# A change to a kernel

A Trainium2 kernel in Tile. Each change is traced through the code before it is run; then its result is given, and at the end why.

## The inputs

From the reference program:

~~~python
D_MODEL = 1024
BATCH = 1
SEQ = 256
DEPTH = 2
GRID_W = 64
CTX_LEN = 256
N_MIXERS = 2
N_MOD = 6
NORM_EPS = 1e-6
POS_BASE = 10000.0
RNN_WIDTH = 1280
RNN_HEADS = 5
RNN_BLOCK = RNN_WIDTH // RNN_HEADS
CONV_WIDTH = 4
CONV_PAD_LEFT = 2
CONV_PAD_RIGHT = CONV_WIDTH - 1 - CONV_PAD_LEFT
LRU_C = 8.0
LAMBDA_MIN = 0.9
LAMBDA_MAX = 0.999
SGU_WIDTH = 2048
SGU_HEADS = 8
SGU_GROUP = SGU_WIDTH // SGU_HEADS
CHUNK = 128
N_EXPERTS = 64
TOP_K = 8
N_GROUPS = 8
TOPK_GROUPS = 4
EXPERTS_PER_GROUP = N_EXPERTS // N_GROUPS
EXPERT_FF = 256
SHARED_FF = 256
ROUTED_SCALE = 2.5
MOE_BLOCK = 128
kernel_name = 'hybrid_rglru_sgu_moe_dit'
_first_inputs = setup_inputs
_narrow_inputs = setup_inputs
~~~

The reference program's inputs, by name, type and shape:

~~~text
x: float32 [1, 256, 1024]
c: float32 [1, 1024]
ctx: float32 [1, 256, 1024]
c_ctx: float32 [1024]
ada_w: float32 [2, 1024, 6144]
ada_b: float32 [2, 6144]
mix_norm_g: float32 [2, 1024]
ffn_norm_g: float32 [2, 1024]
a_w_in: float32 [1, 1024, 2560]
a_conv_w: float32 [1, 4, 1280]
a_conv_b: float32 [1, 1280]
a_gate_r_w: float32 [1, 2, 5, 256, 256]
a_gate_r_b: float32 [1, 2, 1280]
a_gate_i_w: float32 [1, 2, 5, 256, 256]
a_gate_i_b: float32 [1, 2, 1280]
a_lambda: float32 [1, 2, 1280]
a_w_out: float32 [1, 1280, 1024]
b_w_in: float32 [1, 1024, 4096]
b_ln_g: float32 [1, 2048]
b_ln_b: float32 [1, 2048]
b_w_s: float32 [1, 8, 128, 128]
b_b_s: float32 [1, 8, 128]
b_w_out: float32 [1, 2048, 1024]
router_w: float32 [2, 1024, 64]
router_b: float32 [2, 64]
moe_w_gu: float32 [2, 64, 1024, 512]
moe_w_down: float32 [2, 64, 256, 1024]
shared_w_gu: float32 [2, 1024, 512]
shared_w_down: float32 [2, 256, 1024]
final_norm_g: float32 [1024]
~~~

## The kernel

This version passes the check below. Parts that the changes do not touch are left out, as marked.

~~~python
from collections import deque
from contextlib import ExitStack
import numpy as np
import concourse.bass as bass
import concourse.tile as tile
from concourse import mybir
from concourse.bass import ds
F32 = mybir.dt.float32
F32R = mybir.dt.float32r
BF = mybir.dt.bfloat16
I32 = mybir.dt.int32
AF = mybir.ActivationFunctionType
OP = mybir.AluOpType
AX = mybir.AxisListType
P = 128
D = 1024
KD = 8
T = 256
E = 64
NL = 2
# ... lines 21 to 59 stand in the diff
    out = []
    i = 0
    while i < 4:
        n = 1
        while i + n < 4 and units[i + n] == (units[i][0], units[i][1] + 32 * n):
            n += 1
        w = 4 if (n == 4 and i == 0) else 2 if (n >= 2 and i % 2 == 0) else 1
        out.append((units[i][0], units[i][1], 32 * i, 32 * w))
        i += w
    return out
RK, GROUPS = make_plan()
NG = len(GROUPS)
def batch_tiles():
    seen, out = set(), []
    for b in range(NG // 2):
        new = []
        for g in GROUPS[2 * b:2 * b + 2]:
            n = []
            for q, _ in g:
                if q not in seen:
                    seen.add(q)
                    n.append(q)
            new.append(n)
        out.append([(p, q) for n in new for p in range(2) for q in n] + [(2, q) for n in new for q in n])
    return out
BATCH_TILES = batch_tiles()
COLS = {}
def make_consts():
    parts = []
    def put(name, a):
        o = sum(p.shape[1] for p in parts)
        COLS[name] = (o, a.shape[1])
        parts.append(np.ascontiguousarray(a, dtype=np.float32))
    i = np.arange(P)
    put("ident", np.eye(P))
    put("ltri", (i[:, None] < i[None, :]).astype(np.float32))
# ... lines 96 to 105 stand in the diff
    for g, us in enumerate(GROUPS):
        for n, (q, j) in enumerate(us):
            jc[32 * n:32 * n + 32, g] = j + 1 + np.arange(32)
    put("jcol", jc)
    return np.ascontiguousarray(np.concatenate(parts, axis=1))
CONSTS = make_consts()
def make_pe():
    quarter = D // 4
    omega = 1.0 / (np.float32(10000.0) ** (np.arange(quarter, dtype=np.float32) / np.float32(quarter)))
    omega = omega.astype(np.float32)
    def emb(n):
        p = np.arange(n, dtype=np.float32)[:, None] * omega[None, :]
        return np.concatenate([np.sin(p), np.cos(p)], axis=-1)
# ... lines 119 to 121 left out
    return np.ascontiguousarray(np.concatenate(both, axis=1).astype(np.float32))
def prep(i):
    g = {k: np.asarray(v) for k, v in i.items()}
    def col(a):
# ... lines 126 to 129 left out
    o["c"] = col(g["c"])
    o["cc"] = col(g["c_ctx"])
# ... lines 132 to 135 left out
    o["fin_g"] = col(g["final_norm_g"])
    o["a_in"] = g["a_w_in"].reshape(8, P, 10, 2, P).transpose(2, 1, 3, 0, 4).reshape(10, P, 2048)
    o["a_cw"] = g["a_conv_w"].reshape(4, 10, P).transpose(2, 0, 1)
    o["a_cb"] = col(g["a_conv_b"])
# ... lines 140 to 157 left out
    o["m_gu"] = g["moe_w_gu"].reshape(128, 2, 4, P, 512).transpose(0, 1, 3, 2, 4).reshape(128, 2, P, 2048)
    o["m_dn"] = g["moe_w_down"].reshape(128, 2, P, D).transpose(0, 2, 1, 3).reshape(128, P, 2048)
    o["s_gu"] = g["shared_w_gu"].reshape(2, 8, P, 2, 2, P).transpose(0, 3, 2, 4, 1, 5).reshape(2, 2, P, 2048)
    o["s_dn"] = g["shared_w_down"].reshape(2, 2, P, D).transpose(0, 2, 1, 3).reshape(2, P, 2048)
    o = {k: np.ascontiguousarray(v) for k, v in o.items()}
# ... lines 163 to 165 left out
class Stream:
    def __init__(self, nc):
        self.nc = nc
        self.loads, self.tiles, self.where = [], [], []
        self.slots = deque()
        self.freed, self.base, self.taken = set(), 0, 0
        self.ready = {None}
    def grow(self, pool, name, n):
        self.slots.extend([(pool, name)] * n)
        self.pump()
    def shrink(self, pool):
        assert all(w[0] is not pool for w in self.where[self.base:])
        self.slots = deque(x for x in self.slots if x[0] is not pool)
    def add(self, name, fn, need=None):
        self.loads.append((name, fn, need))
    def pump(self):
        while len(self.tiles) < len(self.loads) and self.slots:
            name, fn, need = self.loads[len(self.tiles)]
            if need not in self.ready:
                break
            w = self.slots.popleft()
            t = w[0].tile([P, 2048], F32, name=w[1])
            self.where.append(w)
            self.tiles.append(t)
            fn(t)
    def take(self, name):
        self.pump()
        n = self.reserve(name)
        return n, self.tile(n)
    def reserve(self, name):
        n = self.taken
        self.taken += 1
        assert self.loads[n][0] == name, (self.loads[n][0], name)
        return n
    def tile(self, n):
        self.pump()
        assert n < len(self.tiles), (n, self.loads[n][0])
        return self.tiles[n]
    def free(self, n):
        self.freed.add(n)
        while self.base in self.freed:
            self.slots.append(self.where[self.base])
            self.base += 1
        self.pump()
def build(nc, tc, a, dbg=None):
    es = ExitStack()
    with es:
        pp = es.enter_context(tc.tile_pool(name="pp", bufs=1))
# ... lines 214 to 219 left out
def _body(nc, tc, a, pp, rp, ps, ps1, dr, dbg):
    V, S, G, PE = nc.vector, nc.scalar, nc.gpsimd, nc.tensor
    st = Stream(nc)
    def mm(out, lhsT, rhs, start, stop):
        PE.matmul(out, lhsT, rhs, start=start, stop=stop, skip_group_check=True)
    def mm3(out, wh, wl, xh, xl, start, stop):
        mm(out, wh, xh, start, False)
        mm(out, wh, xl, False, False)
        mm(out, wl, xh, False, stop)
    def bank(shape=(P, 512)):
        return ps.tile(list(shape), F32, name="b")
    def bcast_row(src, n, off=0):
        return bass.AP(tensor=src.tensor, offset=src.offset + off, ap=[[0, P], [1, n]])
    def dump(name, t):
        if dbg and name in dbg:
            nc.sync.dma_start(dbg[name], t)
    def w(name, ap, need=None, parts=None):
        def fn(t):
            if parts is None:
                nc.sync.dma_start(t[:, :ap.shape[-1]], ap)
            else:
                tv = t.rearrange("p (j g c) -> p j g c", j=2, g=2)
                for o, q in enumerate(parts):
                    nc.sync.dma_start(tv[:, :, o, :], q)
        st.add(name, fn, need)
# ... lines 245 to 249 left out
    for h in range(5):
        for e in ["A", 3, "C", 3, "B", 2]:
            if isinstance(e, str):
                plan0.append((e, h))
# ... lines 254 to 256 left out
    assert nf == len(fillers)
    plan0 += [("O", i) for i in range(4)] + [("Q", 0)]
    for kind, i in plan0:
        if kind == "A":
            w("a_in", a["a_in"][5 + i])
        elif kind == "B":
            w("gate", None, parts=[a["a_gr"][i], a["a_gi"][i]])
        elif kind == "C":
            w("a_in", a["a_in"][i])
        elif kind == "O":
            w("a_out", a["a_o1"][i])
        elif kind == "Q":
            w("a_out", a["a_o2"])
        elif kind == "F":
            l, c, k = fillers[i]
# ... lines 272 to 293 stand in the diff
        w("b_v", a["b_v"][i])
    for i in range(8):
        w("b_u", a["b_u"][i])
    for i in range(8):
        w("b_out", a["b_out"][i])
    ffn_loads(1)
    cst = pp.tile([P, CONSTS.shape[1]], F32, name="cst")
    ccs = pp.tile([P, 2, 8], F32, name="ccs")
    S.dma_start(ccs[:, 0, :], a["c"])
    S.dma_start(ccs[:, 1, :], a["cc"])
    xT = pp.tile([P, 8, T], F32, name="xT")
    def small(name, shape, src):
        t = pp.tile([P] + shape, F32, name=name)
        S.dma_start(t, src)
        return t
    C = {k: cst[:, o:o + n] for k, (o, n) in COLS.items()}
    ident = C["ident"]
    adab = pp.tile([P, 2, 6, 8], F32, name="adab")
    mixg = pp.tile([P, 2, 8], F32, name="mixg")
    onesf = pp.tile([P, P], F32, name="onesf")
    V.memset(onesf, 1.0)
# ... lines 315 to 320 left out
    for v in range(2):
        S.activation(out=stat[:, :, v], in_=ccs[:, v, :], func=AF.Silu)
    mod = pp.tile([P, 2, 6, 8], F32, name="mod")
# ... lines 324 to 327 left out
    rs_d = pp.tile([P, 2, P], F32, name="rs_d")
# ... lines 329 to 331 left out
    def late_small():
        later["ffng"] = small("ffng", [2, 8], a["ffn_g"])
        later["fing"] = small("fing", [8], a["fin_g"])
        later["s2"] = pp.tile([P, 8], F32, name="s2")
# ... lines 336 to 340 left out
        S.activation(out=warm_t, in_=warm_t, func=func)
    ada_ps = {}
    def ada_step(l, c, k, tmp):
# ... lines 344 to 346 left out
        n, t = st.take("ada")
        for j in range(4):
            mm(p[32 * j:32 * j + 32, :], stat[:, k, :], t[:, 512 * j:512 * (j + 1)], k == 0, k == 7)
        st.free(n)
        if k == 7:
            r = tmp.tile([P, 16, 32], F32, name="hf", bufs=4)
            V.transpose(out=r.rearrange("p b r -> p (b r)"), in_=p)
            V.tensor_tensor(out=mod[:, l, 2 * c:2 * c + 2, :], in0=r[:, :, 0].rearrange("p (v k) -> p v k", v=2),
# ... lines 355 to 359 left out
        V.scalar_tensor_tensor(out=out, in0=sc, scalar=1.0, in1=g, op0=OP.add, op1=OP.mult)
    def rsqrt(m, n):
# ... lines 362 to 364 left out
        V.tensor_scalar(out=q.bitcast(I32), in0=m.bitcast(I32), scalar1=1, scalar2=None, op0=OP.logical_shift_right)
        V.tensor_scalar(out=h, in0=m, scalar1=-0.5, scalar2=None, op0=OP.mult)
        V.tensor_scalar(out=y.bitcast(I32), in0=q.bitcast(I32), scalar1=-1, scalar2=0x5F3759DF, op0=OP.mult, op1=OP.add)
        cols = [slice(i, i + 1) for i in range(n)]
        for _ in range(3):
# ... lines 370 to 374 left out
    def rstd_of(p, n, out):
        m = pp.tile([P, n], F32, name=f"rs_m{n}")
        for i in range(n):
            V.scalar_tensor_tensor(out=rs_j, in0=p[:, i * P:(i + 1) * P], scalar=1.0 / D, in1=ident, op0=OP.mult, op1=OP.mult,
                                   accum_out=m[:, i:i + 1])
        y = rsqrt(m, n)
        def spread():
            for i in range(n):
                V.tensor_scalar(out=rs_d[:, i % 2, :], in0=ident, scalar1=y[:, i:i + 1], scalar2=None, op0=OP.mult)
                mm(out[:, i * P:(i + 1) * P], onesf, rs_d[:, i % 2, :], i == 0, True)
        return y, spread
    def splitter(tmp, tiles, eng):
        out = []
        def get(q):
            while len(out) < min(q + 3, 4 * len(tiles)):
                i, c = divmod(len(out), 4)
                t = st.tile(tiles[i])[:, 512 * c:512 * c + 512]
                hi = tmp.tile([P, 512], F32R, name="wh", bufs=4)
                lo = tmp.tile([P, 512], F32R, name="wl", bufs=4)
                S.copy(out=hi, in_=t)
                eng(i, c).tensor_tensor(out=lo, in0=t, in1=hi.bitcast(F32), op=OP.subtract)
                out.append((hi, lo))
                if c == 3:
                    st.free(tiles[i])
# ... lines 399 to 402 left out
    class Tail:
        def __init__(self, tmp, l, gain, router):
            self.tmp, self.l, self.gain, self.router = tmp, l, gain, router
            self.p = ps1.tile([P, 512], F32, name="s")
            self.ss = self.p[:, 256:512]
            self.rt = self.p[:, 0:128].rearrange("p (t e) -> p t e", t=2)
            self.sh = self.p[:, 128:192]
            self.first = True
            self.pend = []
            if router:
                rw = later["rw"]
                s2, rws = later["s2"], later["rws"]
                scale_of(s2, mod[:, l, 4, :], later["ffng"][:, l, :])
                V.tensor_tensor(out=rws, in0=rw[:, l], in1=s2.unsqueeze(2).to_broadcast([P, 8, 64]), op=OP.mult)
                for k in range(8):
                    self._mm(self.sh, mod[:, l, 3, k:k + 1].to_broadcast([P, P]), rw[:, l, k, :], k == 7)
            self._mm(self.ss, onesf, epst, False)
        def _mm(self, out, lhsT, rhs, stop):
            mm(out, lhsT, rhs, self.first, stop)
            self.first = False
# ... lines 423 to 428 stand in the diff
        def flush(self):
            for k, q in self.pend:
                if self.router:
                    for tt in range(2):
                        self._mm(self.rt[:, tt, :], xT[:, k, tt * P:(tt + 1) * P], later["rws"][:, k, :], k == 7)
                self._mm(self.ss, onesf, q, k == 7)
            self.pend = []
    def mixer0():
      with tc.tile_pool(name="m0", bufs=1) as mp, tc.tile_pool(name="m0t", bufs=2) as tp:
# ... lines 438 to 446 left out
        pe = tp.tile([P, 272], F32, name="T", bufs=1)
        cx = tp.tile([P, 8, T], F32, name="I", bufs=1)
        nc.sync.dma_start(pe, a["pe"])
        for t, n in ((xT, "x"), (cx, "ctx")):
# ... lines 451 to 455 left out
        st.grow(rp, "wr", RING)
        for t_, n_ in ((cw, "a_cw"), (cb, "a_cb"), (rb_, "a_rb"), (ib_, "a_ib"), (lam, "a_lam")):
            S.dma_start(t_, a[n_])
        for half, e in ((0, pe[:, :16].rearrange("p (k r) -> p k r", k=4).unsqueeze(3).to_broadcast([P, 4, 4, 64])),
                        (1, pe[:, 16:].rearrange("p (k c) -> p k c", k=4).unsqueeze(2).to_broadcast([P, 4, 4, 64]))):
            xv = xT[:, 4 * half:4 * half + 4, :].rearrange("p k (r c) -> p k r c", r=4)
            V.tensor_tensor(out=xv, in0=xv, in1=e, op=OP.add)
        p = bank()
        qx = tp.tile([P, 8, T], F32, name="us", bufs=1)
        qc = [tp.tile([P, 4, T], F32, name="uc", bufs=2) for _ in range(2)]
        for half, src in ((0, xT), (1, cx)):
            mm(p[:, half * T:(half + 1) * T], onesf, epst, half == 0, False)
            for k in (0, 4):
                q = qc[k // 4] if half else qx[:, k:k + 4]
                S.activation(out=q, in_=src[:, k:k + 4, :], func=AF.Square)
                for i in range(4):
                    mm(p[:, half * T:(half + 1) * T], onesf, q[:, i, :], False, k + i == 7)
        rsb = bank()
        _, spread = rstd_of(p, 4, rsb)
# ... lines 475 to 478 left out
        for half, src, dst in ((0, xT, xn), (1, cx, cx)):
            for k in range(8):
                V.tensor_tensor(out=dst[:, k, :], in0=src[:, k, :], in1=rsb[:, half * T:(half + 1) * T], op=OP.mult)
# ... lines 482 to 485 left out
        s2 = mp.tile([P, 2, 10], F32, name="s2")
        S.activation(out=s0, in_=lam, func=AF.Abs)
        S.activation(out=s0, in_=s0, func=AF.Exp, scale=-1.0)
        V.tensor_scalar(out=s1, in0=s0, scalar1=2.0, scalar2=None, op0=OP.add)
        V.reciprocal(out=s1, in_=s1)
        V.tensor_tensor(out=s0, in0=s0, in1=s1, op=OP.mult)
        V.tensor_tensor(out=s1, in0=s0, in1=s0, op=OP.mult)
        nterm = 9
        V.memset(s2, 1.0 / (2 * nterm + 1))
        for i in range(nterm - 1, -1, -1):
            V.tensor_tensor(out=s2, in0=s2, in1=s1, op=OP.mult)
            V.tensor_scalar(out=s2, in0=s2, scalar1=1.0 / (2 * i + 1), scalar2=None, op0=OP.add)
        V.tensor_tensor(out=s2, in0=s2, in1=s0, op=OP.mult)
        V.tensor_scalar(out=s1, in0=lam, scalar1=0.0, scalar2=-2.0, op0=OP.min, op1=OP.mult)
        V.scalar_tensor_tensor(out=nz, in0=s2, scalar=4.0, in1=s1, op0=OP.mult, op1=OP.add)
        V.tensor_scalar(out=nz2, in0=nz, scalar1=-2.0, scalar2=None, op0=OP.mult)
        for t_ in (rb_, ib_):
            V.tensor_scalar(out=t_, in0=t_, scalar1=0.5, scalar2=None, op0=OP.mult)
        V.tensor_copy(out=identb, in_=ident)
        V.tensor_copy(out=ltrib, in_=C["ltri"])
# ... lines 506 to 509 left out
        scale_of(sx, mod[:, 0, 1, :], mixg[:, 0, :])
        scale_of(sc, modc[:, 1, :], mixg[:, 0, :])
        def split_eng(i, c):
            kind, j = plan0[users[i]]
            return G if kind in "ACO" or (kind == "B" and c < 2) else V
        users = [i for i, e in enumerate(plan0) if e[0] != "F"]
        base = st.taken
        wq = splitter(tp, [base + i for i in users], split_eng)
        wq(1)
        for k in range(8):
            for half, src, s_, b_ in ((0, xn, sx, mod[:, 0, 0, :]), (1, cx, sc, modc[:, 0, :])):
                S.activation(out=h0[:, 0, k, half * T:(half + 1) * T], in_=src[:, k, :], func=AF.Identity,
                             scale=s_[:, k:k + 1], bias=b_[:, k:k + 1])
        def h_low(k, f):
            (G if k % 3 == 2 else V).tensor_tensor(out=h0[:, 1, k, :], in0=f.rearrange("p s t -> p (s t)"),
                                                   in1=h0[:, 0, k, :].bitcast(F32), op=OP.subtract)
        fs = []
        for k in range(8):
            f = tp.tile([P, 2, T], F32, name="hf", bufs=4)
            for half, src, s_, b_ in ((0, xn, sx, mod[:, 0, 0, :]), (1, cx, sc, modc[:, 0, :])):
                V.tensor_scalar(out=f[:, half], in0=src[:, k, :], scalar1=s_[:, k:k + 1], scalar2=b_[:, k:k + 1], op0=OP.mult, op1=OP.add)
            fs.append(f)
# ... lines 532 to 535 left out
        def A(h, q):
# ... lines 537 to 539 left out
            def conv(i, p):
# ... lines 541 to 543 left out
                S.activation(out=o, in_=pv, func=AF.Identity, scale=cw[:, 2, ft:ft + 1], bias=cb[:, ft:ft + 1])
# ... lines 545 to 548 left out
                S.copy(out=us[:, 0, i, :], in_=of)
                G.tensor_tensor(out=us[:, 1, i, :], in0=of, in1=us[:, 0, i, :].bitcast(F32), op=OP.subtract)
            ps_ = [bank(), bank()]
# ... lines 552 to 559 left out
        def B(h, q):
            uc, us = ucs.pop(h)
            ta = tp.tile([P, 2, 2, 512], F32, name="T", bufs=1)
# ... lines 563 to 565 left out
            for jt in range(2):
                ft = 2 * h + jt
                for g in range(2):
                    for d in range(2):
                        p = bank()
                        for k in range(2):
                            mm3(p, *cut(wq(q + 2 * jt + g), 2 * d + k), us[:, 0, k, :], us[:, 1, k, :], k == 0, k == 1)
                        S.activation(out=(ta, ti)[g][:, jt, d, :], in_=p, func=AF.Tanh, scale=0.5, bias=(rb_, ib_)[g][:, d, ft:ft + 1])
                for d in range(2):
                    n1, n2 = nz[:, d, ft:ft + 1], nz2[:, d, ft:ft + 1]
                    S.activation(out=te[:, jt, d, :], in_=ta[:, jt, d, :], func=AF.Tanh, scale=n1, bias=n1)
                    S.activation(out=ta[:, jt, d, :], in_=ta[:, jt, d, :], func=AF.Exp, scale=n2, bias=n2)
                uv = uc[:, jt].rearrange("p s t -> p (s t)").unsqueeze(1).to_broadcast([P, 2, 512])
# ... lines 579 to 582 left out
            held.append(lambda: B_end(h, y, ta, te, ti))
        def B_end(h, y, ta, te, ti):
            S.activation(out=te, in_=te, func=AF.Sqrt, scale=-0.25)
# ... lines 586 to 598 left out
            if h < 4:
                done.append(h)
            else:
                gated(h)
        def Cg(i, q):
            p = bank()
# ... lines 605 to 610 left out
        held, done = [], []
        def release():
            while held:
                held.pop()()
        def gated(h):
            yv, gv = ys.pop(h), gs.pop(h)
            hi, lo = (z[:, 2 * h:2 * h + 2, :] for z in (zh, zl))
            V.tensor_tensor(out=yv, in0=yv, in1=gv, op=OP.mult)
            (G if h < 4 else V).tensor_copy(out=hi, in_=yv)
            (G if h < 4 else V).tensor_tensor(out=lo, in0=yv, in1=hi.bitcast(F32), op=OP.subtract)
        def O(i, q):
            ob[i] = bank()
# ... lines 623 to 628 left out
        def Q(_, q):
# ... lines 630 to 639 left out
        for i, (kind, j) in enumerate(plan0):
            if kind == "F":
# ... lines 642 to 645 left out
            if kind == "O" and j == 0:
                tail = Tail(tp, 0, mod[:, 0, 2, :], True)
                warm(AF.Silu)
            n = st.reserve({"A": "a_in", "C": "a_in", "B": "gate", "O": "a_out", "Q": "a_out"}[kind])
            {"A": A, "B": B, "C": Cg, "O": O, "Q": Q}[kind](j, 4 * users.index(n - base))
            if kind == "C":
                if j == 1:
                    late_small()
                while done:
                    gated(done.pop())
        tail.flush()
        return tail
    def mixer1(tail):
      rsb = bank()
      rstd_of(tail.ss, 2, rsb)[1]()
      with tc.tile_pool(name="m1", bufs=1) as mp, tc.tile_pool(name="m1t", bufs=2) as tp:
# ... lines 662 to 665 left out
        scale_of(s_, mod[:, 1, 1, :], mixg[:, 1, :])
        f = u.rearrange("p a (k t) -> p (a k) t", t=T)
        def low(k):
            V.scalar_tensor_tensor(out=h1[:, 1, k, :], in0=f[:, k, :], scalar=mod[:, 1, 0, k:k + 1],
                                   in1=h1[:, 0, k, :].bitcast(F32), op0=OP.add, op1=OP.subtract)
        for k in range(8):
            V.scalar_tensor_tensor(out=f[:, k, :], in0=xT[:, k, :], scalar=s_[:, k:k + 1], in1=rsb[:, :T], op0=OP.mult, op1=OP.mult)
            S.activation(out=h1[:, 0, k, :], in_=f[:, k, :], func=AF.Identity, bias=mod[:, 1, 0, k:k + 1])
# ... lines 674 to 681 left out
        base = st.taken
        names = ["b_v"] * 8 + ["b_u"] * 8 + ["b_out"] * 8
        assert [st.reserve(n) for n in names] == list(range(base, base + 24))
        wq = splitter(tp, list(range(base, base + 24)), lambda i, c: V)
# ... lines 686 to 690 left out
        def proj(c, dst, after):
            pb = [bank(), bank()]
            for k in range(8):
                wts = wq(8 * c + k)
                for tt in range(2):
                    mm3(pb[tt], *(h1[:, x, k, tt * P:(tt + 1) * P] for x in range(2)), *wts, k == 0, k == 7)
            for tt in range(2):
                o = dst[:, tt, 512 * (c % 4):512 * (c % 4) + 512]
                S.activation(out=o, in_=pb[tt], func=AF.Gelu_apprx_tanh)
# ... lines 700 to 702 left out
        for tt in range(2):
            V.bn_aggr(out=mv[:, tt, :], in_=bst[:, tt].rearrange("p c s -> p (c s)"))
        V.tensor_scalar(out=vr, in0=mv[:, :, 1], scalar1=EPS, scalar2=None, op0=OP.add)
        rv = rsqrt(vr, 2)
        def ln_chunk(c):
            cs = slice(512 * c, 512 * c + 512)
# ... lines 709 to 712 left out
            for tt in range(2):
                o = v[:, tt, cs]
                V.tensor_scalar(out=o, in0=o, scalar1=mv[:, tt, 0:1], scalar2=rv[:, tt:tt + 1], op0=OP.subtract, op1=OP.mult)
                G.tensor_tensor(out=o, in0=o, in1=lg, op=OP.mult)
                G.tensor_tensor(out=o, in0=o, in1=lb, op=OP.add)
# ... lines 718 to 722 left out
        def spatial(c, tt):
            p = bank()
            for i in range(2):
                g = 2 * c + i
                mm(p[:, 256 * i:256 * i + 256], ws[:, g, :], v[:, tt, 256 * g:256 * g + 256], i == 0, True)
# ... lines 728 to 733 left out
        def turn(c, tt, z):
            p = bank()
            for j in range(4):
                PE.transpose(p[:, j * P:(j + 1) * P], z[:, j * P:(j + 1) * P], ident)
            pv = p.rearrange("p (j t) -> p j t", j=4)
            hi = zh[:, 4 * c:4 * c + 4, tt * P:(tt + 1) * P]
            S.copy(out=hi, in_=pv)
            V.tensor_tensor(out=zl[:, 4 * c:4 * c + 4, tt * P:(tt + 1) * P], in0=pv, in1=hi.bitcast(F32), op=OP.subtract)
        pend = []
        for c in range(4):
            for tt in range(2):
                pend.append((c, tt, spatial(c, tt)))
                if len(pend) > 2:
                    turn(*pend.pop(0))
        for x in pend:
            turn(*x)
        warm(AF.Silu)
        tl = Tail(tp, 1, mod[:, 1, 2, :], True)
        for dt in range(8):
            p = bank()
            for f in range(16):
                mm3(p[:, :T], *cut(wq(64 + 4 * dt + f // 4), f % 4), zh[:, f, :], zl[:, f, :], f == 0, f == 15)
            tl.flush()
            tl.add(dt, p[:, :T])
        tl.flush()
        return tl
    def moe(l, tail):
      rsb = bank()
      rstd, spread = rstd_of(tail.ss, 2, rsb)
      with tc.tile_pool(name=f"e{l}", bufs=1) as mp, tc.tile_pool(name=f"e{l}t", bufs=2) as tp:
        rb, s2 = later["rb"], later["s2"]
        csh = mp.tile([P, 64], F32, name="csh")
        V.tensor_copy(out=csh, in_=tail.sh)
        sc = mp.tile([P, 2, 64], F32, name="sc")
        for tt in range(2):
            V.scalar_tensor_tensor(out=sc[:, tt, :], in0=tail.rt[:, tt, :], scalar=rstd[:, tt:tt + 1], in1=csh, op0=OP.mult, op1=OP.add)
# ... lines 770 to 800 stand in the diff
        for tt in range(2):
            for g in range(8):
                V.max(out=gm[:, tt, g, :], in_=sel[:, tt, 8 * g:8 * g + 8])
        gs = mp.tile([P, 2, 8], F32, name="gs")
        V.tensor_tensor(out=gs, in0=gm[:, :, :, 0], in1=gm[:, :, :, 1], op=OP.add)
        m8 = mp.tile([P, 2, 8], F32, name="m8")
        for tt in range(2):
# ... lines 808 to 810 left out
        for tt in range(2):
            V.match_replace(out=kp[:, tt, :], in_to_replace=m8[:, tt, :], in_values=gs[:, tt, :], imm_value=-3e38)
        V.tensor_scalar(out=kp, in0=kp, scalar1=-2e38, scalar2=None, op0=OP.is_le)
        neg = mp.tile([P, 2, 8], F32, name="neg")
        V.tensor_scalar(out=neg, in0=kp, scalar1=1e30, scalar2=-1e30, op0=OP.mult, op1=OP.add)
        selv = sel.rearrange("p t (g e) -> p (t g) e", g=8)
        V.tensor_tensor(out=selv, in0=selv, in1=kp.rearrange("p t g -> p (t g)").unsqueeze(2).to_broadcast([P, 16, 8]), op=OP.mult)
        V.tensor_tensor(out=selv, in0=selv, in1=neg.rearrange("p t g -> p (t g)").unsqueeze(2).to_broadcast([P, 16, 8]), op=OP.add)
        m8b = mp.tile([P, 2, 8], F32, name="m8b")
        mk = mp.tile([P, 2, 64], F32, name="mk")
        for tt in range(2):
            V.max(out=m8b[:, tt, :], in_=sel[:, tt, :])
            V.match_replace(out=mk[:, tt, :], in_to_replace=m8b[:, tt, :], in_values=sel[:, tt, :], imm_value=-3e38)
# ... lines 824 to 831 stand in the diff
        for tt in range(2):
            mm(ncol, mb[:, tt].rearrange("p c e -> p (c e)"), onesb[:, 0:1], tt == 0, tt == 1)
        for tt in range(2):
            mm(nrow, onesb, mb[:, tt, 0, :], False, tt == 1)
        mm(pos[:, 0, :], ltrib, mb[:, 0, 0, :], False, True)
        mm(pos[:, 1, :], ltrib, mb[:, 1, 0, :], False, False)
        mm(pos[:, 1, :], onesb, mb[:, 0, 0, :], False, True)
        ag = mp.tile([P, 2, 128], F32, name="ag")
        gsum = mp.tile([P, 2], F32, name="gsum")
        nc_ = mp.tile([P, 1], F32, name="nc_")
        kc = mp.tile([P, 1], F32, name="kc")
        V.tensor_scalar(out=kc, in0=ncol, scalar1=64.0, scalar2=C["kcol"], op0=OP.mult, op1=OP.add)
        kr = mp.tile([P, 64], F32, name="kr")
        V.scalar_tensor_tensor(out=kr, in0=nrow, scalar=64.0, in1=C["krow"], op0=OP.mult, op1=OP.add)
        junk = mp.tile([P, 128], F32, name="junk")
        rank = mp.tile([P, 1], F32, name="rank")
# ... lines 848 to 854 stand in the diff
        V.tensor_scalar(out=order, in0=po[0:1, 0:64], scalar1=float(64 * l), scalar2=None, op0=OP.add)
        orders[l] = order
        st.ready.add(("order", l))
        V.tensor_copy(out=nc_, in_=ncol)
        V.scalar_tensor_tensor(out=ag[:, :, 0:64], in0=pos, scalar=1.0, in1=mk, op0=OP.add, op1=OP.mult)
        for tt in range(2):
            V.scalar_tensor_tensor(out=ag[:, tt, 64:], in0=sc[:, tt, :], scalar=1.0, in1=mk[:, tt, :],
                                   op0=OP.mult, op1=OP.mult, accum_out=gsum[:, tt:tt + 1])
        V.reciprocal(out=gsum, in_=gsum)
# ... lines 864 to 870 stand in the diff
        agt = mp.tile([P, T], F32, name="agt")
        V.tensor_copy(out=agt, in_=pt[:, :T])
        cape = mp.tile([P, 1], F32, name="cape")
# ... lines 874 to 880 stand in the diff
        V.tensor_copy(out=aqt, in_=p1[:, :T])
        for tt in range(2):
# ... lines 883 to 890 stand in the diff
        V.tensor_copy(out=flag, in_=pf[0:1, 0:1])
        xt = mp.tile([P, 2, 2, D], F32R, name="xt")
        for tt in range(2):
            for half in range(2):
                p = bank()
                for k in range(4):
                    PE.transpose(p[:, k * P:(k + 1) * P], hT[:, 4 * half + k, tt * P:(tt + 1) * P], ident)
                hi = xt[:, 0, tt, 512 * half:512 * half + 512]
                S.copy(out=hi, in_=p)
                V.tensor_tensor(out=xt[:, 1, tt, 512 * half:512 * half + 512], in0=p, in1=hi.bitcast(F32), op=OP.subtract)
        Ss, STs, xgs, gts = {}, {}, {}, {}
        def build_s(b):
            s = tp.tile([P, 2, 256], F32R, name="S", bufs=3)
            Ss[b] = s
            for i in range(2):
                for q, j, o, wd in runs(GROUPS[2 * b + i]):
                    for tt in range(2):
                        G.tensor_scalar(out=s[:, tt, i * P + o:i * P + o + wd], in0=C["iota1"][:, j:j + wd],
                                        scalar1=agq[:, tt, q:q + 1], scalar2=None, op0=OP.is_equal)
        def gather(b, half):
            if half == 0:
                xgs[b] = tp.tile([P, 8, 256], F32, name="xg", bufs=2)
            xg, s = xgs[b], Ss[b]
            for d2 in range(2 * half, 2 * half + 2):
                p = bank()
                for i in range(2):
                    for n in range(4):
                        mm(p[:, 256 * i:256 * i + 256], xt[:, n // 2, n % 2, (2 * d2 + i) * P:(2 * d2 + i + 1) * P], s[:, n % 2, :], n == 0, n == 3)
                o = xg[:, 2 * d2:2 * d2 + 2, :].rearrange("p a s -> p (a s)")
                if d2 % 2:
                    S.copy(out=o, in_=p)
                else:
                    V.tensor_copy(out=o, in_=p)
        def slot_side(g):
            s = Ss[g // 2]
            p = bank()
            rr = runs(GROUPS[g])
            for q, j, o, wd in rr:
                mm(p[o:o + wd, :T], identb[:, q:q + 1].to_broadcast([P, wd]), aqt, True, True)
# ... lines 930 to 932 left out
            p = bank()
            for q, j, o, wd in rr:
                for tt in range(2):
                    mm(p[o:o + wd, 0:1], s[:, tt, (g % 2) * P + o:(g % 2) * P + o + wd].bitcast(F32), agq[:, tt, 64 + q:65 + q], tt == 0, tt == 1)
# ... lines 937 to 941 left out
        for g, us in enumerate(GROUPS):
            for q, _ in us:
                last_use[q] = g
        hts, ys = {}, {}
        def take_batch(b):
            for part, q in BATCH_TILES[b]:
                wt.setdefault(q, [None] * 3)[part] = st.reserve(f"m{part}")
        def gate_up(g):
            xg = xgs[g // 2]
            b0 = (g % 2) * P
            p = bank()
            rr = runs(GROUPS[g])
            for k in range(8):
                for q, j, o, wd in rr:
                    mm(p[o:o + wd, :], xg[:, k, b0 + o:b0 + o + wd], st.tile(wt[q][k // 4])[:, 512 * (k % 4):512 * (k % 4) + 512], k == 0, k == 7)
                if k % 4 == 3:
                    for q in sorted({u[0] for u in GROUPS[g]}):
                        if last_use[q] == g:
                            st.free(wt[q][k // 4])
            h = tp.tile([P, 256], F32, name="h", bufs=3)
            S.activation(out=h, in_=p[:, :256], func=AF.Silu)
            V.tensor_tensor(out=h, in0=h, in1=p[:, 256:], op=OP.mult)
            hts[g] = h
        def flip(g):
            h = hts[g]
            p = bank()
            for k in range(2):
                PE.transpose(p[:, k * P:(k + 1) * P], h[:, k * P:(k + 1) * P], ident)
            o = tp.tile([P, 2, P], F32, name="ht", bufs=3)
            S.copy(out=o, in_=p[:, :256].rearrange("p (k s) -> p k s", k=2))
            hts[g] = o
        def down(g):
            o_ = hts.pop(g)
            rr = runs(GROUPS[g])
            y = tp.tile([P, 2, D], F32R, name="Y", bufs=2)
            for c in range(2):
                p = bank()
                for k in range(2):
                    for q, j, o, wd in rr:
                        mm(p[o:o + wd, :], o_[:, k, o:o + wd], st.tile(wt[q][2])[:, 1024 * k + 512 * c:1024 * k + 512 * c + 512], k == 0, k == 1)
                hi = y[:, 0, 512 * c:512 * c + 512]
                S.activation(out=hi, in_=p, func=AF.Copy, scale=gts[g])
# ... lines 984 to 986 left out
            for q in sorted({u[0] for u in GROUPS[g]}):
                if last_use[q] == g:
                    st.free(wt[q][2])
        def scatter(b):
            for d2 in range(4):
                p = bank()
                for i in range(2):
# ... lines 994 to 1019 stand in the diff
                build_s(b + 1)
            take_batch(b)
            gate_up(g0)
            slot_side(g0)
            slot_side(g1)
            if b:
                scatter(b - 1)
            gate_up(g1)
            flip(g0)
            if b + 1 < NB:
                gather(b + 1, 0)
            down(g0)
            flip(g1)
            if b + 1 < NB:
# ... lines 1034 to 1040 stand in the diff
            mm(pg[0:64, :T], ident[:, 64:128], agt, True, True)
            lgt = tp.tile([P, T], F32, name="h", bufs=3)
            V.tensor_scalar(out=lgt[0:64, :], in0=agt[0:64, :], scalar1=cape[0:64, :], scalar2=None, op0=OP.is_gt)
            V.tensor_tensor(out=lgt[0:64, :], in0=lgt[0:64, :], in1=pg[0:64, :T], op=OP.mult)
# ... lines 1045 to 1063 stand in the diff
                        p = bank()
                        for k in range(8):
                            mm(p[:, :T], ws_[k // 4][:, 512 * (k % 4) + f * P:512 * (k % 4) + f * P + P], hT[:, k, :], k == 0, k == 7)
                        pq.append(p)
                    S.activation(out=hh[:, j, :], in_=pq[0][:, :T], func=AF.Silu)
                    V.tensor_tensor(out=hh[:, j, :], in0=hh[:, j, :], in1=pq[1][:, :T], op=OP.mult)
                    V.tensor_tensor(out=hh[:, j, :], in0=hh[:, j, :], in1=gr, op=OP.mult)
                ws_.append(tp.tile([P, 2048], F32, name="xg", bufs=2))
                nc.sync.dma_start(ws_[2], a["m_dn"][ds(r + 64 * l, 1)].rearrange("o p f -> (o p) f"))
                for dt in range(8):
# ... lines 1074 to 1087 stand in the diff
        dump("x1", xT)
        tail = mixer1(tail)
        dump("x2", xT)
        tail = moe(1, tail)
        st.shrink(rx)
    with tc.tile_pool(name="fin", bufs=1) as tp:
        rsb = bank()
        rstd_of(tail.ss, 2, rsb)[1]()
        o = tp.tile([P, 8, T], F32, name="o")
        for k in range(8):
            V.scalar_tensor_tensor(out=o[:, k, :], in0=xT[:, k, :], scalar=later["fing"][:, k:k + 1], in1=rsb[:, :T],
# ... lines 1099 to 1101 left out
    assert st.taken == len(st.loads)
def kernel(**inputs):
# ... lines 1104 to 1107 left out
    aps = {k: nc.dram_tensor("in_" + k, v.shape, mybir.dt.from_np(v.dtype), kind="ExternalInput").ap()
           for k, v in arrays.items()}
    aps["out"] = nc.dram_tensor("out", (P, 8, T), F32, kind="ExternalOutput").ap()
    with tile.TileContext(nc) as tc:
        build(nc, tc, aps)
    r = run_bass_kernel_spmd(nc, [{"in_" + k: v for k, v in arrays.items()}], core_ids=[0])
    o = r.results[0]["out"]
    return np.ascontiguousarray(o.transpose(2, 1, 0).reshape(1, T, D))
~~~

## The check

Each version is built for the chip and then run in the instruction-level simulator with its race detector on. The run must end, and the outputs must be finite and agree with the reference within bounds. A version can fail by a data race, a semaphore race, a deadlock, NaN or inf, wrong values, a read of memory that it has not written, or a refusal by the build. The simulator fills memory that was never written with NaN and refuses most reads of bytes that still belong to an earlier tile. Tile gives a tile its slot at its first write; tiles of one tag take their slots in the order in which the code first writes them, while other ready work may be reordered; a deadlock over slots is found when the kernel is built.

## Change 1, to the kernel above

~~~diff
--- before.py
+++ after.py
@@ -21,39 +21,27 @@
 EPS = 1e-6
 RING = 8
 EXTRA = 3
-UNITS = [8, 6, 6, 6, 5] + [4] * 4 + [3] * 4 + [2] * 18 + [1] * 33
+NAT = 3
+UNITS = [0, 6, 6, 5, 5] + [4] * 4 + [3] * 5 + [2] * 20 + [1] * 27 + [0] * NAT
+KINDS = {"a": (6, 1, 1), "b": (5, 3), "c": (4, 2, 1, 1), "d": (3, 1, 2, 1, 1), "e": (2, 2, 2, 1, 1), "f": (2, 2, 2, 2)}
+BATCHES = "bdacedcecadbcef"
 def make_plan():
     by = {}
     for r, u in enumerate(UNITS):
         by.setdefault(u, []).append(r)
-    def one(u):
-        r = by[u].pop(0)
-        return [(r, 32 * i) for i in range(u)]
-    def batch(kind):
-        if kind == 1:
-            return [one(8)]
-        if kind == 2:
-            return [one(5), one(3)]
-        if kind == 3:
-            return [one(6), one(1), one(1)]
-        if kind == 4:
-            return [one(4), one(2), one(1), one(1)]
-        if kind == 6:
-            return [one(2), one(1), one(1), one(2), one(1), one(1)]
-        if kind == 50:
-            return [one(3), one(1), one(2), one(1), one(1)]
-        return [one(2), one(2), one(2), one(1), one(1)]
+    order = [0]
     groups = []
-    for kind in [1, 50, 3, 5, 4, 6, 2, 50, 4, 3, 5, 4, 50, 3, 4, 5]:
-        units = [u for x in batch(kind) for u in x]
+    for kind in BATCHES:
+        units = []
+        for u in KINDS[kind]:
+            r = by[u].pop(0)
+            order.append(r)
+            units += [(r, 32 * i) for i in range(u)]
         assert len(units) == 8
         groups += [units[:4], units[4:]]
-    assert not any(by.values())
-    order = []
-    for g in groups:
-        for r, _ in g:
-            if r not in order:
-                order.append(r)
+    assert not any(v for u, v in by.items() if u)
+    order += list(range(E - NAT, E))
+    assert sorted(order) == list(range(E))
     pos = {r: q for q, r in enumerate(order)}
     return order, [[(pos[r], j) for r, j in g] for g in groups]
 def runs(units):
@@ -96,10 +84,11 @@
     put("blk", (i[:, None] // 64 == i[None, :] // 64).astype(np.float32))
     put("iota1", np.broadcast_to(np.arange(1, 257), (P, 256)))
     put("rk", np.broadcast_to(np.array(RK + RK), (P, 128)))
-    caps = np.array([32 * UNITS[r] for r in RK])
+    caps = np.array([32 * UNITS[r] or T for r in RK])
     put("cap", np.broadcast_to(caps, (P, 64)))
-    put("krow", np.broadcast_to(63 - np.arange(64), (P, 64)))
-    put("kcol", (63 - i % 64)[:, None])
+    key = 63 - np.arange(64) - 32768 * (np.arange(64) < NAT)
+    put("krow", np.broadcast_to(key, (P, 64)))
+    put("kcol", key[i % 64][:, None])
     put("ecol", (i % 64)[:, None])
     put("eps", np.full((P, 1), EPS))
     jc = np.zeros((P, NG))
@@ -272,22 +261,26 @@
             w("ada", a["ada_w"][l, c, k])
     orders = {}
     def moe_loads(l):
-        for b in range(NG // 2):
-            for part, q in BATCH_TILES[b]:
-                def fn(t, q=q, part=part, l=l):
-                    if part == 0:
-                        orders[l, q] = nc.sync.value_load(orders[l][0:1, q:q + 1], min_val=64 * l, max_val=64 * l + 63)
-                    e = orders[l, q]
-                    if part < 2:
-                        src = a["m_gu"][ds(e, 1), part]
-                    else:
-                        src = a["m_dn"][ds(e, 1)]
-                    nc.sync.dma_start(t, src.rearrange("o p f -> (o p) f"))
-                st.add(f"m{part}", fn, ("order", l))
+        for part, q in [(0, 0), (1, 0), (2, 0)] + [x for b in BATCH_TILES for x in b]:
+            def fn(t, q=q, part=part, l=l):
+                if part == 0:
+                    orders[l, q] = nc.sync.value_load(orders[l][0:1, q:q + 1], min_val=64 * l, max_val=64 * l + 63)
+                e = orders[l, q]
+                if part < 2:
+                    src = a["m_gu"][ds(e, 1), part]
+                else:
+                    src = a["m_dn"][ds(e, 1)]
+                nc.sync.dma_start(t, src.rearrange("o p f -> (o p) f"))
+            st.add(f"m{part}", fn, ("order", l))
     def ffn_loads(l):
         for i in range(2):
             w("s_gu", a["s_gu"][l, i])
+        for e in range(NAT):
+            for i in range(2):
+                w("n_gu", a["m_gu"][64 * l + e, i])
         w("s_dn", a["s_dn"][l])
+        for e in range(NAT):
+            w("n_dn", a["m_dn"][64 * l + e])
         moe_loads(l)
     ffn_loads(0)
     for i in range(8):
@@ -423,6 +416,8 @@
         def add(self, dt, y):
             V.scalar_tensor_tensor(out=xT[:, dt, :], in0=y, scalar=self.gain[:, dt:dt + 1], in1=xT[:, dt, :],
                                    op0=OP.mult, op1=OP.add)
+            self.square(dt)
+        def square(self, dt):
             q = self.tmp.tile([P, T], F32, name="gl", bufs=2)
             S.activation(out=q, in_=xT[:, dt, :], func=AF.Square)
             self.pend.append((dt, q))
@@ -770,31 +765,61 @@
         S.activation(out=sc, in_=sc, func=AF.Tanh, scale=0.5)
         spread()
         V.tensor_scalar(out=sc, in0=sc, scalar1=0.5, scalar2=0.5, op0=OP.mult, op1=OP.add)
-        rkeep = mp.tile([P, 2], F32, name="rkeep")
         rsc = mp.tile([P, T], F32, name="rsc")
         S.copy(out=rsc, in_=rsb[:, :T])
         hT = tp.tile([P, 8, T], F32, name="Y", bufs=2)
-        def make_h(t, r):
-            for k in range(8):
-                G.tensor_tensor(out=t[:, k, :], in0=xT[:, k, :], in1=r, op=OP.mult)
-                S.activation(out=t[:, k, :], in_=t[:, k, :], func=AF.Identity, scale=s2[:, k:k + 1], bias=mod[:, l, 3, k:k + 1])
-        make_h(hT, rsc)
+        for k in range(8):
+            G.tensor_tensor(out=hT[:, k, :], in0=xT[:, k, :], in1=rsc, op=OP.mult)
+            S.activation(out=hT[:, k, :], in_=hT[:, k, :], func=AF.Identity, scale=s2[:, k:k + 1], bias=mod[:, l, 3, k:k + 1])
         dump(f"hf{l}", hT)
-        acc = mp.tile([P, 8, T], F32, name="acc")
-        hs = mp.tile([P, 2, T], F32, name="hs")
-        sn = [st.take("s_gu"), st.take("s_gu")]
-        sv = [t.rearrange("p (f k c) -> p f k c", f=2, k=8) for _, t in sn]
-        shp = {}
-        def shared(j, k0, k1):
-            if k0 == 0:
-                shp[j] = [bank(), bank()]
-            for k in range(k0, k1):
-                for x in range(2):
-                    mm(shp[j][x][:, :T], sv[x][:, j, k, :], hT[:, k, :], k == 0, k == 7)
-            if k1 == 8:
-                S.activation(out=hs[:, j, :], in_=shp[j][0][:, :T], func=AF.Silu)
-        def shared_mul(j):
-            V.tensor_tensor(out=hs[:, j, :], in0=hs[:, j, :], in1=shp[j][1][:, :T], op=OP.mult)
+        def into_x(d, y):
+            V.scalar_tensor_tensor(out=xT[:, d, :], in0=y, scalar=mod[:, l, 5, d:d + 1], in1=xT[:, d, :], op0=OP.mult, op1=OP.add)
+        ups = deque()
+        hs = mp.tile([P, NAT + 2, 2, T], F32, name="hs")
+        def dense(n, wt_of, done):
+            def step(j, k0, p):
+                if k0 == 0:
+                    p += [bank(), bank()]
+                for k in range(k0, k0 + 2):
+                    for x in range(2):
+                        mm(p[x][:, :T], wt_of(x, j, k), hT[:, k, :], k == 0, k == 7)
+                if k0 == 6:
+                    S.activation(out=hs[:, n, j, :], in_=p[0][:, :T], func=AF.Silu)
+                    ups.insert(min(1, len(ups)), lambda: V.tensor_tensor(out=hs[:, n, j, :], in0=hs[:, n, j, :], in1=p[1][:, :T], op=OP.mult))
+                    if j:
+                        done()
+            for j in range(2):
+                p = []
+                ups.extend([lambda j=j, k0=k0, p=p: step(j, k0, p) for k0 in range(0, 8, 2)])
+        def up(n=1):
+            for _ in range(n):
+                if ups:
+                    ups.popleft()()
+        def expert(n, names):
+            ns = [st.reserve(x) for x in names]
+            dense(n, lambda x, j, k: st.tile(ns[k // 4])[:, 512 * (k % 4) + 256 * x + 128 * j:512 * (k % 4) + 256 * x + 128 * j + 128],
+                  lambda: [st.free(i) for i in ns])
+        sn = [st.reserve("s_gu") for _ in range(2)]
+        dense(0, lambda x, j, k: st.tile(sn[x])[:, 1024 * j + 128 * k:1024 * j + 128 * k + 128], lambda: [st.free(i) for i in sn])
+        for e in range(NAT):
+            expert(1 + e, ["n_gu"] * 2)
+        def gate_row(n, col):
+            p = bank()
+            mm(p[:, :T], col.to_broadcast([P, P]), agt, True, True)
+            V.tensor_tensor(out=hs[:, n], in0=hs[:, n], in1=p[:, :T].unsqueeze(1).to_broadcast([P, 2, T]), op=OP.mult)
+        def dense_down(first, ns):
+            for d2 in range(4):
+                p = bank()
+                for i in range(2):
+                    d = 2 * d2 + i
+                    for m, n in enumerate(ns):
+                        for k in range(2):
+                            mm(p[:, 256 * i:256 * i + 256], st.tile(n)[:, 1024 * k + d * P:1024 * k + d * P + P], hs[:, first + m, k, :],
+                               m == 0 and k == 0, m == len(ns) - 1 and k == 1)
+                for i in range(2):
+                    into_x(2 * d2 + i, p[:, 256 * i:256 * i + 256])
+            for n in ns:
+                st.free(n)
         sel = mp.tile([P, 2, 64], F32, name="sel")
         V.tensor_tensor(out=sel, in0=sc, in1=rb[:, l, :].unsqueeze(1).to_broadcast([P, 2, 64]), op=OP.add)
         gm = mp.tile([P, 2, 8, 8], F32, name="gm")
@@ -824,8 +849,7 @@
         V.tensor_scalar(out=mk, in0=mk, scalar1=-2e38, scalar2=None, op0=OP.is_le)
         mb = mp.tile([P, 2, 2, 64], BF, name="mb")
         V.tensor_copy(out=mb, in_=mk.unsqueeze(2).to_broadcast([P, 2, 2, 64]))
-        V.tensor_copy(out=rkeep, in_=rstd)
-        shared(0, 0, 4)
+        up(2)
         pc = bank()
         pos = pc[:, 0:128].rearrange("p (t e) -> p t e", t=2)
         nrow, ncol = pc[:, 128:192], pc[:, 192:193]
@@ -848,7 +872,7 @@
         V.scalar_tensor_tensor(out=junk[:, :64], in0=kr, scalar=kc, in1=onesf[:, :64], op0=OP.is_gt, op1=OP.mult, accum_out=rank)
         pb = mp.tile([P, 128], F32, name="pb")
         V.scalar_tensor_tensor(out=pb, in0=C["rk"], scalar=rank, in1=C["blk"], op0=OP.is_equal, op1=OP.mult)
-        shared(0, 4, 6)
+        up()
         po = bank()
         mm(po[0:1, 0:64], C["ecol"][0:64, :], pb[0:64, 0:64], True, True)
         order = mp.tile([1, 64], I32, name="order")
@@ -864,7 +888,7 @@
         for tt in range(2):
             V.tensor_scalar(out=ag[:, tt, 64:], in0=ag[:, tt, 64:], scalar1=gsum[:, tt:tt + 1], scalar2=2.5, op0=OP.mult, op1=OP.mult)
         dump(f"ag{l}", ag)
-        shared(0, 6, 8)
+        up(2)
         pt = bank()
         for tt in range(2):
             PE.transpose(pt[:, tt * P:(tt + 1) * P], ag[:, tt, :], ident)
@@ -874,7 +898,7 @@
         V.scalar_tensor_tensor(out=junk[:, :64], in0=pb[:, :64], scalar=1.0, in1=C["cap"], op0=OP.mult, op1=OP.mult, accum_out=cape)
         over = mp.tile([P, 1], F32, name="over")
         V.tensor_tensor(out=over, in0=nc_, in1=cape, op=OP.is_gt)
-        shared(1, 0, 2)
+        up()
         p1, p2 = bank(), bank()
         mm(p1[:, :T], pb, agt, True, True)
         aqt = mp.tile([P, T], BF, name="aqt")
@@ -883,8 +907,7 @@
             mm(p2[:, tt * P:(tt + 1) * P], agt[:, tt * P:(tt + 1) * P], pb, tt == 0, True)
         agq = mp.tile([P, 2, 128], F32, name="agq")
         V.tensor_copy(out=agq, in_=p2[:, :T].rearrange("p (t q) -> p t q", t=2))
-        shared_mul(0)
-        shared(1, 2, 4)
+        up()
         pf = bank()
         mm(pf[0:1, 0:1], over[0:64, :], onesf[0:64, 0:1], True, True)
         flag = mp.tile([1, 1], I32, name="flag")
@@ -994,26 +1017,22 @@
                     for n in range(4):
                         g = 2 * b + n // 2
                         mm(p[:, 256 * i:256 * i + 256], ys[g][:, n % 2, (2 * d2 + i) * P:(2 * d2 + i + 1) * P], STs[g], n == 0, n == 3)
-                av = acc[:, 2 * d2:2 * d2 + 2, :].rearrange("p a t -> p (a t)")
-                V.tensor_tensor(out=av, in0=av, in1=p, op=OP.add)
+                for i in range(2):
+                    into_x(2 * d2 + i, p[:, 256 * i:256 * i + 256])
         NB = NG // 2
         build_s(0)
-        shared(1, 4, 8)
-        shared_mul(1)
-        for n, _ in sn:
-            st.free(n)
+        up(4)
         gather(0, 0)
         gather(0, 1)
-        n, t = st.take("s_dn")
-        tv = t.rearrange("p (k d) -> p k d", k=2)
-        for d2 in range(4):
-            p = bank()
-            for i in range(2):
-                for k in range(2):
-                    mm(p[:, 256 * i:256 * i + 256], tv[:, k, (2 * d2 + i) * P:(2 * d2 + i + 1) * P], hs[:, k, :], k == 0, k == 1)
-            S.copy(out=acc[:, 2 * d2:2 * d2 + 2, :].rearrange("p a t -> p (a t)"), in_=p)
-        st.free(n)
-        dump(f"sh{l}", acc)
+        up(1 << 10)
+        for e in range(NAT):
+            gate_row(1 + e, ident[:, 64 + e:65 + e])
+        dense_down(0, [st.reserve("s_dn")] + [st.reserve("n_dn") for _ in range(NAT)])
+        expert(NAT + 1, ["m0", "m1"])
+        up(1 << 10)
+        gate_row(NAT + 1, pb[:, 64:65])
+        dense_down(NAT + 1, [st.reserve("m2")])
+        dump(f"sh{l}", xT)
         for b in range(NB):
             g0, g1 = 2 * b, 2 * b + 1
             if b + 1 < NB:
@@ -1034,7 +1053,6 @@
                 gather(b + 1, 1)
             down(g1)
         scatter(NB - 1)
-        dump(f"acc{l}", acc)
         fv = nc.values_load(flag[0:1, 0:1], min_val=0, max_val=64)
         with tc.If(fv > 0):
             pg = bank()
@@ -1045,19 +1063,22 @@
             scr = dr.tile([64, T], F32, name=f"scr{l}")
             nc.sync.dma_start(scr, lgt[0:64, :])
             hT = tp.tile([P, 8, T], F32, name="Y", bufs=2)
-            rs2 = bank()
-            for i in range(2):
-                V.tensor_scalar(out=rs_d[:, i, :], in0=ident, scalar1=rkeep[:, i:i + 1], scalar2=None, op0=OP.mult)
-                mm(rs2[:, i * P:(i + 1) * P], onesf, rs_d[:, i, :], i == 0, True)
-            V.tensor_copy(out=rsc, in_=rs2[:, :T])
-            make_h(hT, rsc)
+            for tt in range(2):
+                for half in range(2):
+                    c = slice(512 * half, 512 * half + 512)
+                    z = tp.tile([P, 512], F32, name="xg", bufs=2)
+                    V.tensor_tensor(out=z, in0=xt[:, 0, tt, c].bitcast(F32), in1=xt[:, 1, tt, c].bitcast(F32), op=OP.add)
+                    p = bank()
+                    for k in range(4):
+                        PE.transpose(p[:, k * P:(k + 1) * P], z[:, k * P:(k + 1) * P], ident)
+                    V.tensor_copy(out=hT[:, 4 * half:4 * half + 4, tt * P:(tt + 1) * P], in_=p.rearrange("p (k t) -> p k t", k=4))
             with tc.For_i(0, E, 1) as r:
                 ws_ = [tp.tile([P, 2048], F32, name="xg", bufs=2) for _ in range(2)]
                 for i in range(2):
                     nc.sync.dma_start(ws_[i], a["m_gu"][ds(r + 64 * l, 1), i].rearrange("o p f -> (o p) f"))
                 gr = tp.tile([P, T], F32, name="h", bufs=3)
                 nc.sync.dma_start(gr, scr[ds(r, 1), :].to_broadcast([P, T]))
-                hh = tp.tile([P, 2, T], F32, name="hh", bufs=1)
+                hh = hs[:, 0]
                 for j in range(2):
                     pq = []
                     for f in (j, 2 + j):
@@ -1074,14 +1095,13 @@
                     p = bank()
                     for k in range(2):
                         mm(p[:, :T], ws_[2][:, 1024 * k + dt * P:1024 * k + dt * P + P], hh[:, k, :], k == 0, k == 1)
-                    V.tensor_tensor(out=acc[:, dt, :], in0=acc[:, dt, :], in1=p[:, :T], op=OP.add)
-        tl = Tail(tp, l, mod[:, l, 5, :], False)
+                    into_x(dt, p[:, :T])
+        tl = Tail(tp, l, None, False)
         for dt in range(8):
-            tl.add(dt, acc[:, dt, :])
+            tl.square(dt)
             tl.flush()
         return tl
     tail = mixer0()
-    dump("x0", xT)
     with tc.tile_pool(name="rx", bufs=EXTRA) as rx:
         st.grow(rx, "wx", EXTRA)
         tail = moe(0, tail)
~~~

### Trace

1. Hunks in order.
- Plan: `NAT = 3`, new `UNITS`, `KINDS`, `BATCHES`; `order` starts with rank 0 and ends with ranks 61 to 63; NG becomes 30.
- Constants: `caps` is T for zero-unit ranks; `krow` and `kcol` drop by 32768 for experts 0 to 2.
- Loads: three q=0 tiles precede the batches; six `n_gu` and three `n_dn` tiles are new.
- `Tail.square` is split out.
- `moe` head: `acc`, `rkeep`, `make_h` go; `hs` is [P,5,2,256]; `into_x`, `ups`, `dense`, `gate_row`, `dense_down` are new (PSUM tag "b", xT).
- `shared` calls become `up` calls.
- `scatter` writes xT; the dense down passes are new.
- If block: hT is rebuilt from `xt` through tag "xg"; `hh = hs[:, 0]`.
- The final `Tail` only squares.

2. Plan counts. `UNITS` has 5+4+5+20+27+3 = 64 entries and 22+16+15+40+27 = 120 units, which is 15 batches of 8. `BATCHES` holds a:2, b:2, c:4, d:2, e:4, f:1. Sixes 2, fives 2, fours 4, threes 2+2 = 4, twos 4+2+12+4 = 22, ones 4+8+6+8 = 26. `UNITS` lists five threes, twenty twos and 27 ones, so the letters need recounting.

3. Recount by position: b,d,a,c,e,d,c,e,c,a,d,b,c,e,f. That gives d:3 and e:3, correcting step 2. Threes 2+3 = 5, twos 4+3+9+4 = 20, ones 4+8+9+6 = 27. Both asserts hold. In kind d the two-unit expert sits at positions 4 and 5, an even offset in the second group.

4. Ranks. `kc = 64*count + key`. Counts are at most 256, so a native key is at most 16384+63−32768 = −16321, below every other key (at least 0). Experts 0 to 2 therefore take ranks 61 to 63, at q = 61 to 63, absent from `GROUPS`. All values are exact in fp32. Caps for q = 0, 61, 62, 63 are `0 or T` = 256, and `is_gt` on a count of at most 256 is false, so the If path adds nothing twice for them.

5. Reserve order against load order. Loads: s_gu×2, n_gu×6, s_dn, n_dn×3, m0, m1, m2, batches. Reserves: `sn`, three `expert(1 + e, ["n_gu"] * 2)`, s_dn, n_dn×3, `["m0", "m1"]`, `"m2"`, `take_batch`. The name assert in `reserve` holds.

6. The `ups` queue. It starts with 32 steps. `up(2)` runs k0 = 0, 2; `up()` runs 4; `up(2)` runs 6, which inserts the multiply at index 1, then j=1 k0=0; `up()` runs multiply (0,0); `up()` runs j=1 k0=2. `up(4)` runs 4, 6 (with `done()`), expert 1 j=0 k0=0, multiply (0,1). At the last step the queue is empty, `min(1, 0)` = 0, and the multiply runs next inside `up(1 << 10)`. Each lambda binds `j` and `p` as arguments of `step`.

7. Do enough PSUM slots exist? After `up(4)`, expert 1's pair is open across the eight `xt` banks' successors in `gather`, which need one more slot at a time. Earlier, `rsb` was released by `S.copy(out=rsc...)`. At `p1, p2`, pair (0,0) has one bank pending its multiply and pair (0,1) is open: three plus `p1`, `p2` plus `pt`, whose reader `agt` precedes. The old code held the same point with `shared(1, 0, 2)` before `shared_mul(0)`, also three. The `bufs` of `ps` is in lines left out; the peak here is five live banks.

8. Stream slots. RING + EXTRA = 11. At `moe` entry all mixer tiles are freed, and the 11 slots take s_gu×2, n_gu×6, s_dn, n_dn×2. The third n_dn loads once `done()` frees s_gu. `dense_down(0, …)` holds four tiles at once, well below 11. The m tiles wait on `("order", l)`, added before the frees; `pump` then traces `value_load` after `order` is written. No tile is asked for before it exists, and each freed slot's readers are already traced.

9. Weight indices. `m_gu` part k//4 holds 4 blocks of 512; the If path uses `f * P` with f in (j, 2+j), equal to `256 * x + 128 * j`. `s_gu` as (f k c) gives `1024 * j + 128 * k`. Down tiles use `1024 * k + d * P`, maximum 1024+896+128 = 2048.

10. Gates. `agt` rows 64+e hold expert e's gate per token, zero when unselected. `ident[:, 64 + e]` broadcast selects that row on all partitions. `pb[p, 64]` is `rk[64] == rank` times `blk`; `rk[64] = RK[0] = 0`, and `blk` keeps partitions 64 to 127, so it selects the gate row of the rank-0 expert, the same one `order[0]` loads. `rank` is valid on the upper half because `mb` duplicates the mask and `kcol` uses `i % 64`. A broadcast stationary operand appears already in `Tail`, in fp32.

11. Accumulation in `dense_down`. Group i=0 finishes all eight matmuls before i=1 starts. The Trainium skill, "PSUM — Partial Sum Buffer", states that a first matmul clears bits, not data, so columns 0 to 255 survive. `into_x` and `gate_row` each take one PSUM tensor input; `mod[:, l, 5, d:d + 1]` is a pointer scalar.

12. Is xT overwritten before its old readers finish? Those readers, among them the router matmuls in `flush` and the hT multiplies, are all traced earlier, so Tile orders the writes after them. Gain times each partial sum, added in turn, equals gain times the total.

13. Tag "Y", bufs 2. hT's last reader is now the rank-0 expert's `step`, before any `down`. `y` for g0 takes the second slot and g1 takes hT's slot; both free at `scatter`. Nothing reads hT later outside the If.

14. If path. xT has changed, so hT is rebuilt as hi+lo of `xt`, written fully in the transposing loop; `z` transposes back to [d, token]. The four `z` tiles rotate two "xg" slots, each consumed before the next write. `hh = hs[:, 0]` is rewritten by Silu before use. The branch runs only if a rank exceeds its cap.

15. Space. `hs` grows 2 to 10 KiB; `acc` (8 KiB), `hh` (2 KiB) and `rkeep` go, and `jcol` shrinks: net about −2 KiB. `self.gain` of None is never indexed, since `square` skips it.

16. Weighing. Counts, reserve order, gates and indices all close. The riskiest new access is `gate_row(NAT + 1, pb[:, 64:65])`, closed by `C["blk"]` and `order = [0]`. Residual risk lies in PSUM slot count and left-out lines. The version should pass.

Verdict before the run: it passes the check (chance of passing: 77 in 100).

### Result

The version passed the check.

## Why change 1 passed

A near version read memory that it had not written, or went out of bounds:

~~~text
RuntimeError: Attempt to read data for sbuf tensor hs_2467 (id: 357) accessed memory that's potentially conflicting with
  - zh_103 (line 434, 
~~~

From that version to this one:

~~~diff
--- before.py
+++ after.py
@@ -1025,10 +1025,10 @@
         gather(0, 0)
         gather(0, 1)
-        up(len(ups) + 2)
+        up(1 << 10)
         for e in range(NAT):
             gate_row(1 + e, ident[:, 64 + e:65 + e])
         dense_down(0, [st.reserve("s_dn")] + [st.reserve("n_dn") for _ in range(NAT)])
         expert(NAT + 1, ["m0", "m1"])
-        up(len(ups) + 2)
+        up(1 << 10)
         gate_row(NAT + 1, pb[:, 64:65])
         dense_down(NAT + 1, [st.reserve("m2")])
~~~

The most fragile place is the drain of `ups`, a queue that grows while it is popped. Each `k0 == 6` step runs `ups.insert(...)` for its multiply, so the length at a call understates the work left.

Four `dense` calls queue 32 steps. The six earlier `up` calls make 11 pops (9 steps, 2 multiplies) and leave 23. Draining needs 23 + 6 = 29 pops. `up(1 << 10)` pops until `if ups:` fails, so `hs[:, 1:4]` is fully written before `gate_row` reads it.

The near version's `up(len(ups) + 2)` gives 25 pops. It stops before k0 = 2, 4, 6 of expert n=3, j=1 and their multiply, so the Silu into `hs[:, 3, 1, :]` is not yet traced. `gate_row(3, …)` reads `in0=hs[:, n]` whole and is the likely reader of `hs_2467`; the message does not name the instruction. Those bytes still belonged to `zh_103`, an earlier tile.

The count comes from the code; the refusal to read an earlier tile's bytes comes from the message. The second call alone would have sufficed (8 + 2 = 10), but three leftover steps made it need 14 against 13 (not run separately). The simulator pass settles nothing about the chip.

The trace in hindsight. Step 6 decided it, following the inserted multiplies into `up(1 << 10)`, without the total of 29 pops.

False steps:
- Step 2, "d:2, e:4": d:3, e:3, corrected in step 3.
- Step 7, "eight `xt` banks": 2 × 2 = 4.
- Step 7, "pair (0,0) has one bank pending its multiply" at `p1, p2`: the `up()` just before is pop 6, that multiply, so two dense banks are open, not three. With `p1` and `p2` that makes four live banks there, not the stated peak of five; only the old code held three dense banks at that point.

Step 7 rested on the left-out `bufs` of `ps`; the build settles that slots suffice. Step 16 named `gate_row(NAT + 1, …)` as riskiest; the near fault likely lay at `gate_row(3, …)`. The If path of step 14 may not have run.

To carry over. When build-time work is deferred in a queue whose entries insert further entries, count the pops including the inserts. Confirm that the queue is empty before the first traced read of the tile those entries write.
